# A change to a kernel

A Trainium2 kernel in raw Bass. Each change is traced through the code before it is run; then its result is given, and at the end why.

## The inputs

From the reference program:

~~~python
D_MODEL = 1024
BATCH = 1
SEQ = 512
DEPTH = 1
ATTN_HEADS = 8
ATTN_KV_HEADS = 2
ATTN_HEAD_DIM = 64
Q_PER_KV = ATTN_HEADS // ATTN_KV_HEADS
WINDOW = 128
ATTN_BLOCK = WINDOW
ATTN_WIDTH = ATTN_HEADS * ATTN_HEAD_DIM
KV_WIDTH = ATTN_KV_HEADS * ATTN_HEAD_DIM
HGRN_HEADS = 4
HGRN_KEY_DIM = 128
HGRN_VAL_DIM = 128
HGRN_WIDTH = HGRN_HEADS * HGRN_VAL_DIM
HGRN_KEY_WIDTH = HGRN_HEADS * HGRN_KEY_DIM
HGRN_CHUNK = 32
MIX_WIDTH = ATTN_WIDTH + HGRN_WIDTH
IN_SPLITS = [ATTN_WIDTH, KV_WIDTH, KV_WIDTH, HGRN_KEY_WIDTH, HGRN_KEY_WIDTH, HGRN_WIDTH, HGRN_WIDTH]
IN_WIDTH = sum(IN_SPLITS)
N_GROUPS = 4
EXPERTS_PER_GROUP = 8
N_EXPERTS = N_GROUPS * EXPERTS_PER_GROUP
TOP_K = 2
EXPERT_FF = D_MODEL // 4
NORM_EPS = 1e-6
NEG_INF = -1e30
CTX_LEN = 256
GRID_W = 64
SGU_WIDTH = 1024
SGU_GROUPS = 8
SGU_GROUP_DIM = SGU_WIDTH // SGU_GROUPS
CHUNK = 128
TINY_DIM = 64
ATTN_BLOCK_2 = 128
ROPE_BASE = 10000.0
NA_HEADS = 16
NA_HEAD_DIM = 32
NA_WIDTH = NA_HEADS * NA_HEAD_DIM
def setup_inputs(seed=0):
    out = dict(first_inputs(seed))
    for name, value in second_inputs(seed + 1).items():
        if name != "x":
            out[name + "_2"] = value
    return out
def setup_inputs(seed=0):
    import zlib
    import numpy as np
    out = dict(_drawn_inputs(seed))
    spreads = {}
    factors = {'ln1_pre': 2.955,
     'ln1_post': 3.207,
     'ln2_post': 13.303,
     'attn_out_norm': 3.31,
     'hgrn_lb': 8.0,
     'hgrn_out_norm': 3.701,
     'b_router_group': 8.0,
     'b_router_expert': 3.698,
     'b_in_2': 15.474,
     'sgu_ln_b_2': 82.647,
     'na_rpb_2': 29.793,
     'attn_sinks': 8.0,
     'ctx_2': 25.84,
     'b_ada_2': 3.023,
     'sgu_ln_g_2': 9.554,
     'sgu_b_s_2': 9.303,
     'c_ctx_2': 6.795,
     'tiny_w_o_2': 3.37,
     'b_router_2': 3.001}
    for name, (base, spread) in spreads.items():
        noise = np.random.default_rng([zlib.crc32(name.encode()), seed]).standard_normal(out[name].shape)
        drawn = base * np.exp(spread * noise) if base else spread * noise
        out[name] = __import__('jax').numpy.asarray(drawn.astype(out[name].dtype))
    for name, factor in factors.items():
        out[name] = (out[name] * factor).astype(out[name].dtype)
    return out
~~~

## The kernel

This version passes the check below. Parts that the changes do not touch are left out, as marked.

~~~python
import concourse.bass as bass
from concourse import mybir
from contextlib import ExitStack
F32 = mybir.dt.float32
F32R = mybir.dt.float32r
BF16 = mybir.dt.bfloat16
I32 = mybir.dt.int32
U32 = mybir.dt.uint32
ALU = mybir.AluOpType
ACT = mybir.ActivationFunctionType
AXX = mybir.AxisListType.X
EPS = 1e-6
# ... lines 13 to 26 left out
        self.make, self.counting, self.sems, self.stages = make, True, {}, []
    def sem(self, name):
        if self.counting:
            return None
        if name not in self.sems:
            self.sems[name] = self.make(name)
        return self.sems[name]
class Stage:
    def __init__(self, book, name):
        self.book, self.name, self.at, self.count = book, name, {}, {}
        book.stages.append(self)
    def up(self, who, *key, by=1):
        self.count[who] = self.count.get(who, 0) + by
        if self.book.counting:
            assert key not in self.at, (self.name, key)
            self.at[key] = (who, self.count[who])
        assert self.at[key] == (who, self.count[who])
        return self.book.sem(f"{self.name}_{who}"), by
    def to(self, *key):
        if self.book.counting:
            return None, 0
        who, value = self.at[key]
        return self.book.sem(f"{self.name}_{who}"), value
# ... lines 50 to 52 left out
    def wait_ge(self, sem, value):
        if sem is not None and self.seen.get(id(sem), 0) < value:
            self.eng.wait_ge(sem, value)
            self.seen[id(sem)] = value
class Slot:
    def __init__(self, ring, at, ap, free, name):
        self.ring, self.at, self.ap, self.free, self.name = ring, at, ap, free, name
    def up(self):
        return self.ring.stage.up(f"slot{self.ring.lane.get(self.at, self.at)}", *self.name, by=16)
    @property
    def landed(self):
        return self.ring.stage.to(*self.name)
class Ring:
    def __init__(self, book, name, bufs):
        self.book, self.bufs, self.stage, self.table, self.lane = book, list(bufs), Stage(book, name), {}, {}
        self.reset()
    def reset(self):
        self.until = [[] for _ in self.bufs]
        self.order = list(range(len(self.bufs)))
    def turn(self, stage, key, out, order=None):
        order = self.order if order is None else order
        at = order.pop(0)
        order.append(at)
        free = [st.to(*key) for st, key in self.until[at]]
        self.until[at] = [(stage, out)]
        self.table[(stage.name, key)] = at
        return Slot(self, at, self.bufs[at], free, (stage.name,) + key)
    def of(self, stage, *key):
        at = self.table.get((stage.name, key), 0) if self.book.counting else self.table[(stage.name, key)]
        return Slot(self, at, self.bufs[at], None, (stage.name,) + key)
def cut(ap, k):
    return ap.rearrange("p (a b) -> p a b", a=k)
def bc(ap, shape):
    return ap.broadcast_to(shape)
def build(nc, a, out):
    ctx = ExitStack()
    with ctx:
        book = Book(lambda name: ctx.enter_context(nc.semaphore(name)))
        ARENA = 53000
        A_AT = (nc.sbuf_base + 63) // 64 * 64
        A = nc.alloc_sbuf_tensor_at("arena", [128, ARENA], F32, offset=A_AT)
        psum = [ctx.enter_context(nc.psum_tensor(f"ps{i}", [128, 512], F32))[:, :] for i in range(8)]
        banks = Ring(book, "bank", psum)
        top = [0]
        def mem(n, at=None):
            if at is None:
                at = top[0]
                top[0] += n
            assert at + n <= ARENA
            return A[:, at:at + n]
        def tensor_at(name, n, dt, word):
            return nc.alloc_sbuf_tensor_at(name, [128, n], dt, offset=A_AT + 4 * word)[:, :]
        def dram(name, shape):
            return nc.dram_tensor(name, shape, F32, kind="Internal").ap()
        NS = 6
        slots = [mem(2048) for _ in range(NS)]
        X_AT = top[0]
        X = mem(4096)
        HT_AT = top[0]
        HT = mem(4096)
        ACC_AT = top[0]
        ACC = mem(4096)
        SCR_AT = top[0]
        SCR = mem(4096)
# ... lines 117 to 121 left out
        ident = mem(128)
# ... lines 123 to 152 left out
        LOW = top[0] = (top[0] + 15) // 16 * 16
# ... lines 154 to 160 left out
        MORE1 = [HT_AT, HT_AT + 2048, SCR_AT, ACC_AT, ACC_AT + 2048]
# ... lines 162 to 168 stand in the diff
                     tensor_at(f"wl{tag}{q}", 1024, F32R, at + 2048 * q + 1024)) for q in range(2)]
        def pair_tiles(tag, hi_at, lo_at):
            return [[tensor_at(f"{tag}{n}{k}", 512, F32R, o + 512 * k) for k in range(8)]
                    for n, o in (("hi", hi_at), ("lo", lo_at))]
        HP1 = pair_tiles("h1", HT_AT, ACC_AT)
        W1S = halves("a", SCR_AT)
# ... lines 175 to 179 left out
        at = LOW
# ... lines 181 to 185 left out
        def stage(name):
            return Stage(book, name)
# ... lines 188 to 190 left out
        def pe_mm(pe, pairs, o, start=True, stop=True, check=False):
            for i, (l, r) in enumerate(pairs):
                z = pe.matmul(o, l, r, start=start and i == 0, stop=stop and i == len(pairs) - 1, skip_group_check=check)
            return z
# ... lines 195 to 207 left out
        def pe_turn(pe, w, st, tag, k, srcs, out, nt=4, order=None):
# ... lines 209 to 214 left out
        def sp_weight(sp, w, st, i, src, n, out, order=None):
            s = ring.turn(st, ("w", i), out, order)
            for f in s.free:
                w.wait_ge(*f)
            sp.dma_start(s.ap[:, 0:n], src).then_inc(*s.up())
        def act_hi(act, w, st, i, q, W, n, need=()):
# ... lines 221 to 228 left out
        def dve_lo(dve, w, st, i, q, W, n):
# ... lines 230 to 232 left out
            hi, lo = (v[:, 0:n // 2] for v in W[q])
            dve.tensor_tensor(lo, s.ap[:, q * (n // 2):(q + 1) * (n // 2)], hi.bitcast(F32), ALU.subtract).then_inc(
                *st.up("dve", "lo", i, q))
        def three(st, mv):
            (sh, sl), (mh, ml) = st, mv
            return [(sh, mh), (sh, ml), (sl, mh)]
        def pe_feat(pe, w, st, i, q, js, W, H, n=2048, order=None):
            wh, wl = (cut(v[:, 0:n // 2], 4) for v in W[q])
            w.wait_ge(*st.to("lo", i, q))
            for j in js:
# ... lines 243 to 247 left out
                pairs = []
# ... lines 249 to 252 left out
        def pe_tokm(pe, w, st, i, q, c0, c1, W, H, bias=None, n=2048, order=None, between=None, need=None):
            wh, wl = (cut(v[:, 0:n // 2], 4) for v in W[q])
# ... lines 255 to 293 left out
        ADA = [(a["ada1"], MOD1, bada1, 1), (a["ada2"], MOD2, bada2, 2)]
# ... lines 295 to 307 left out
        def sp_ada(sp, w, n, order=None):
# ... lines 309 to 346 left out
        def dve_ada(dve, w, n):
            layer, sec, half = PAIRS[n]
            _, MOD, bias, width = ADA[layer]
# ... lines 350 to 357 left out
        def dve_spread(dve, w, st, tag, layer, sec, G, need=()):
            dve_diag(dve, w, st, tag, layer, sec, G, need)
            dve_spread_rows(dve, w, st, tag, G)
        def dve_diag(dve, w, st, tag, layer, sec, G, need=()):
            _, MOD, _, width = ADA[layer]
# ... lines 363 to 374 left out
        def pe_spread(pe, w, st, tag, G, order=None):
# ... lines 376 to 413 left out
        def act_norm_split(act, w, st, G, S, H, ks):
            w.wait_ge(*st.to("G", ks[0] // 4))
            for k in ks:
                if k % 2 == 0:
# ... lines 418 to 420 left out
                    act.activation(split_full(k), banks.of(st, "n", "T", k).ap, ACT.Identity, bias=S[:, k:k + 1],
                                   scale=G[:, k:k + 1]).then_inc(*st.up("act", "full", k))
                w.wait_ge(*st.to("full", k))
                act.activation(H[0][k], split_full(k), ACT.Copy).then_inc(*st.up("act", "hhi", k))
        def dve_scale_cols(dve, w, st, key, layer, sec, j, g, dst):
            _, MOD, _, width = ADA[layer]
            w.wait_ge(*ada.to(*mod_of(layer, sec)))
# ... lines 428 to 434 stand in the diff
            dve.memset(ones_b, 1.0).then_inc(*cst.up("dve", "bf", 0))
            dve.tensor_copy(ltri_b, ltri).then_inc(*cst.up("dve", "bf", 1))
            for v in range(2):
                dve.tensor_scalar(cut(iotaD[:, 128 * v:128 * v + 128], 2), bc(iota128[:, 64 * v:64 * v + 64].unsqueeze(1), [128, 2, 64]),
                                  1.0, None, ALU.add).then_inc(*cst.up("dve", "slots", v))
            for t in range(4):
                dve.memset(TOKC[:, t, 1:2], 256.0 * t - 1024.0).then_inc(*cst.up("dve", "tile", t))
                dve.tensor_scalar(TOKC[:, t, 0:1], p, 2.0, None, ALU.mult).then_inc(*cst.up("dve", "tok", t))
            dve.tensor_scalar(KHC[:, 1:2], p, 64.0, -1.0, ALU.is_ge, ALU.mult).then_inc(*cst.up("dve", "h", 0))
# ... lines 444 to 452 left out
        V = cut(take(512), 4)
# ... lines 454 to 458 left out
        PT = cut(slots[5], 16)
        LBR = take(1024)
        KD = cut(take(2048), 4)
# ... lines 462 to 468 stand in the diff
            for i, (dst, src) in enumerate(((ALB, a["alibi"]), (LBR[:, 0:512], row("attn_norm")),
                                            (LBR[:, 512:1024], row("hgrn_norm")))):
                pool.dma_start(dst, src).then_inc(*ld.up("alb", "alb", i, by=16))
        def dve_floor(dve, w):
# ... lines 473 to 475 left out
            dve.tensor_tensor(e0, lb2[:, 0:4], lbm, ALU.subtract).then_inc(*w1.up("dve", "e0"))
            dve.tensor_tensor(e1, lb2[:, 4:8], lbm, ALU.subtract).then_inc(*w1.up("dve", "e1"))
# ... lines 478 to 496 left out
        at1, hg, wo = stage("at"), stage("hg"), stage("wo")
# ... lines 498 to 1023 left out
        n2 = stage("n2")
        RB, TB1, MB1 = [0, 1, 2, 3], [4, 5], [6]
        def pe_rows_tile(pe, w, st, lhs, t):
            for half in range(2):
                b = banks.turn(st, ("r", t, half), ("y", t, half), RB)
                for f in b.free:
                    w.wait_ge(*f)
                for i in (2 * half, 2 * half + 1):
                    s = ring.of(st, "w", i)
                    w.wait_ge(*s.landed)
                    wv = cut(s.ap, 8)
                    z = pe_mm(pe, [(lhs[:, k, t * 128:(t + 1) * 128], wv[:, k, :]) for k in range(8)],
                              b.ap[:, i % 2 * 256:(i % 2 + 1) * 256])
                z.then_inc(*st.up("pe", "r", t, half))
        def pe_tile_turn(pe, w, st, t, xn, nt=4):
# ... lines 1039 to 1057 left out
        def pe_tile_major(pe, w, st, t, halves=range(2)):
# ... lines 1059 to 1120 left out
        def act_tile_major(act, w, st, t, H, halves=range(2)):
# ... lines 1122 to 1203 left out
        at = LOW + 1024
# ... lines 1205 to 1297 left out
        def act_router1(act, w):
# ... lines 1299 to 1301 left out
            w.wait_ge(*n2.to("ez"))
# ... lines 1303 to 1308 stand in the diff
        YBALL = take(512 * NY)
        YB = [YBALL[:, 512 * i:512 * i + 512] for i in range(NY)]
# ... lines 1311 to 1317 stand in the diff
        LTMP, LPL, LROW = take(8), take(2), take(2).bitcast(I32)
        DSP = take(1024)
        at = (at + 15) // 16 * 16
# ... lines 1321 to 1323 left out
        WREST = [take(256) for _ in range(2)]
# ... lines 1325 to 1328 left out
        assert at <= ARENA
        class Experts:
            def __init__(self, tag, E, V, K, S, mask, maskr, weights, H, gu, dn, Y):
                self.tag, self.E, self.V, self.K, self.S = tag, E, V, K, S
# ... lines 1333 to 1341 stand in the diff
                    v = DSP[:, used[0]:used[0] + n]
# ... lines 1343 to 1347 left out
                self.oe, self.sta, self.pad, self.base, self.b1, self.pairs = (tk(1) for _ in range(6))
                self.tab, self.tabB, self.nov = tk(128).bitcast(I32), tk(128), tk(1).bitcast(I32)
                self.RW = RWT[:, 0:24 * E].rearrange("p (t e j) -> p t e j", t=4, j=6)
# ... lines 1351 to 1357 stand in the diff
                    self.lpb = [tensor_at(f"lpb{j}", 512, BF16, X_AT + 3584 + 256 * j) for j in range(2)]
# ... lines 1359 to 1492 left out
        def dve_rows(dve, w, x, q):
# ... lines 1494 to 1498 left out
            dve.tensor_scalar(s1, GI[:, 2 * q:2 * q + 2], float(x.K), x.KH, ALU.mult, ALU.add).then_inc(*st.up("dve", "s1", q))
            w.wait_ge(*st.to("s1", q))
            dve.tensor_tensor(SI[:, 2 * q:2 * q + 2], s1, v[:, :, 2], ALU.add).then_inc(*st.up("dve", "si", q))
# ... lines 1502 to 1513 stand in the diff
            pool.indirect_dma_start(x.Y, bass.IndirectOffsetOnAxis(ap=SI[:, u:u + 1], axis=0), YB[u % NY], None,
                                    bounds_check=1024 * x.K - 1, oob_is_err=False).then_inc(
                *x.st.up(f"yo{u % NY}", "yo", u, by=16))
        def pe_xrows(pe, w, x, e):
            for v in range(x.V):
                u = x.V * e + v
                b = banks.turn(x.st, ("xt", u), ("xe", u), BX)
                for f in b.free:
# ... lines 1522 to 1538 stand in the diff
                if i < 2:
                    s = ring.turn(x.st, ("gu", e, i), ("g", e, 0) if x.V == 1 and i == 0 else ("g", e))
# ... lines 1541 to 1557 left out
                flags[e] = pe.value_load(x.big[0:1, e:e + 1], min_val=0, max_val=1)
        def pe_gate(pe, w, x, e):
# ... lines 1560 to 1566 stand in the diff
            for f in b.free:
                w.wait_ge(*f)
            w.wait_ge(*s0.landed)
            w.wait_ge(*st.to("xe", x.V * e))
            if x.V == 1:
                pe_gate_part(pe, b.ap, X[:, 0:512], wk, range(4), 0).then_inc(*st.up("pe", "g", e, 0))
                w.wait_ge(*s1.landed)
                pe_gate_part(pe, b.ap, X[:, 0:512], wk, range(4, 8), 0).then_inc(*st.up("pe", "g", e))
                return
            w.wait_ge(*s1.landed)
            w.wait_ge(*st.to("xe", 2 * e + 1))
            with pe.If(flags[e] > 0):
# ... lines 1579 to 1585 stand in the diff
            return pv[:, :, 0, :], pv[:, :, 1, :], cut(H, 2)
        def act_gate(act, w, x, e):
            g, _, hv = gate_views(x, e)
            w.wait_ge(*x.st.to("g", e))
            if e >= 2:
                w.wait_ge(*x.st.to("ht", e - 2))
            act.activation(hv, g, ACT.Silu).then_inc(*x.st.up("act", "silu", e))
        def dve_gate(dve, w, x, e):
            _, u, hv = gate_views(x, e)
            w.wait_ge(*x.st.to("silu", e))
            dve.tensor_tensor(hv, hv, u, ALU.mult).then_inc(*x.st.up("dve", "h", e))
        def pe_hidden(pe, w, x, e):
            b = banks.turn(x.st, ("ht", e), ("hte", e), [5])
            for f in b.free:
# ... lines 1600 to 1613 stand in the diff
                    z = pe.matmul(b[64 * h:64 * h + 64, :], T[:, s * 128 + 64 * j:s * 128 + 64 * j + 64],
                                  wv[:, j, h * 512:h * 512 + 512], start=j == 0, stop=j == 1, tile_position=(0, 64 * h))
            return z
# ... lines 1617 to 1623 stand in the diff
                    w.wait_ge(*f)
            w.wait_ge(*s.landed)
            w.wait_ge(*st.to("hte", e))
            if x.V == 2:
                with pe.If(flags.pop(e) > 0):
                    pe_down_part(pe, bs[1].ap, T, wv, 1)
            pe_down_part(pe, bs[0].ap, T, wv, 0).then_inc(*st.up("pe", "d", e))
# ... lines 1631 to 1742 left out
                    dve_ctx(dve, w, e)
# ... lines 1744 to 1753 stand in the diff
                    for v in range(x.V):
                        pool_gather(pool, w, x, x.V * (e + ahead) + v)
# ... lines 1756 to 1759 left out
        def sp_experts(sp, w, x, lo, hi):
            for e in range(lo, hi):
                sp_expert(sp, w, x, e)
        class Further:
# ... lines 1764 to 1770 stand in the diff
        LXT, LG0, LG1, LNI, LHT, LD = range(6)
# ... lines 1772 to 1806 left out
        def further_fetch(pool, x, n):
            return pool.indirect_dma_start(x.lxg[n], None, x.H, bass.IndirectOffsetOnAxis(ap=LIX[n][0], axis=0),
                                           bounds_check=1023, oob_is_err=False)
# ... lines 1810 to 1813 left out
        def last_user(x, ring_length, n):
            return max(u for u in range(x.V * x.E) if u % ring_length == n)
# ... lines 1816 to 1853 left out
        def pool_further_fetches(pool, w, x, L):
# ... lines 1855 to 1861 stand in the diff
                for n in range(2):
                    further_fetch(pool, x, n).then_inc(L.sem(f"xg{n}"), 16)
        def dve_further(dve, w, x, L):
            w.wait_ge(*x.st.to("d", x.S - 1))
            if book.counting:
                return
            n = turns(dve, x)
            sp_, sa, sv = L.sem("pe"), L.sem("act"), L.sem("dve")
# ... lines 1870 to 1945 left out
        def pool_further(pool, w, x, L):
# ... lines 1947 to 1951 left out
            if not book.counting:
                for j in range(2):
                    pool.indirect_dma_start(x.lyb[j], None, x.H, bass.IndirectOffsetOnAxis(ap=GI[:, 0:1], axis=0),
                                            bounds_check=1023, oob_is_err=False).then_inc(L.sem(f"yo{j}"), 16)
# ... lines 1956 to 1961 left out
                            pool.sem_inc(L.sem("mark"), 1)
                            further_fetch(pool, x, j).then_inc(L.sem(f"xg{j}"), 16)
                            pool.wait_ge(sv, v_at(i, j, LY))
                            pool.sem_inc(L.sem("mark"), 1)
# ... lines 1966 to 1969 left out
                    pool.sem_inc(L.sem("mark"), 1)
# ... lines 1971 to 2010 left out
                        sp.sem_inc(L.sem("mark"), 1)
# ... lines 2012 to 2081 left out
        xa = Experts("a", 32, 1, 2, 32, m1v, M1, w1v, H1, a["egu1"], a["ed1"], Y1)
# ... lines 2083 to 2086 left out
        def sp_more(x, at, until):
            ring.order.insert(at[0], at[1])
            ring.until[at[1]] = until
        CTXJ, CTXS = [13, 14, 4, 11, 12], [4, 5, NS + 7, NS + 8, NS + 7]
        def sp_ctx(sp, w, c):
# ... lines 2092 to 2094 left out
                w.wait_ge(*f)
# ... lines 2096 to 2108 stand in the diff
                    ring.order.remove(CX)
# ... lines 2110 to 2150 left out
        at = LOW
# ... lines 2152 to 2155 left out
        HC_AT = at
# ... lines 2157 to 2159 left out
        TT_AT = at
# ... lines 2161 to 2165 left out
        BIN_AT = at
# ... lines 2167 to 2180 left out
        NQ = cut(ACC[:, 0:2048], 4)
# ... lines 2182 to 2239 left out
        def act_l2(act, w):
# ... lines 2241 to 2279 left out
            for i in (11, 12):
                for j in range(2):
                    c = (2 * (i - 9) + j) % 4
                    w.wait_ge(*w2.to(*(("ctx", i) if j else ("ctx0", i))))
                    act.activation(NKC[:, c, :], banks.of(w2, "ck", i, j).ap[:, 0:256], ACT.Identity,
                                   bias=binc[:, 8 + 2 * (i - 9) + j:9 + 2 * (i - 9) + j]).then_inc(*w2.up("act", "ckout", i, j))
# ... lines 2286 to 2349 left out
        w2 = stage("w2")
# ... lines 2351 to 2357 left out
        def sp_w2(sp, w):
            ring.order[:] = [0, 1]
            for i in range(23):
                sp_weight(sp, w, w2, i, SRC2[i], width2(i), ("lo", i, 1))
                if i == 0:
                    sp_ctx(sp, w, 4)
                if i >= 15:
                    name, src, n = ("a", a["wupa"], 2048) if i < 19 else ("b", a["wupb"], 1024)
                    c = (i - 15) % 4
                    s = ring.turn(w2, ("up", name, c), ("up", name, c, 1))
# ... lines 2368 to 2373 stand in the diff
        def dve_lo2(dve, w, i):
            for q in range(2):
                dve_lo(dve, w, w2, i, q, W2S, width2(i))
        def pe_w2_feat(pe, w, i):
            for q in range(2):
                pe_feat(pe, w, w2, i, q, (0, 1), W2S, HP2).then_inc(*w2.up("pe", "mm", i, q))
        def pe_w2_tokm(pe, w, i, m, bias, need=None, order=None):
            for q in range(2):
                pe_tokm(pe, w, w2, i, q, 0, m, W2S, HP2, bias, width2(i), order, need=need).then_inc(*w2.up("pe", "mm", i, q))
# ... lines 2383 to 2392 left out
        def pe_ctx_tokm(pe, w, i):
            wv = ctx_weights(w, i)
# ... lines 2395 to 2398 left out
        def pe_ctx_feat(pe, w, i, js=range(2)):
            wv = ctx_weights(w, i)
# ... lines 2401 to 2404 left out
        def pe_ctx_tiny(pe, w):
            wv = ctx_weights(w, 4)
# ... lines 2407 to 2419 left out
        def act_v(act, w):
            for i in range(5):
                act_hi2(act, w, i + 1)
                if i < 4:
                    w.wait_ge(*w2.to("mm", i, 1))
# ... lines 2425 to 2427 left out
        def dve_v(dve, w):
            for i in range(5):
                dve_lo2(dve, w, i + 1)
            w.wait_ge(*w2.to("mm", 4, 1))
            for tp in range(2):
# ... lines 2433 to 2439 stand in the diff
            sn = rope[:, 128:256].rearrange("p (t a i) -> p t a i", t=4, a=2)
# ... lines 2441 to 2444 left out
            for q in range(2):
# ... lines 2446 to 2448 left out
                if q:
                    w.wait_ge(*ro.to("turned", 0, 1))
                dve.tensor_tensor(p1, x1, cs, ALU.mult).then_inc(*ro.up("dve", "x1c", q))
                dve.tensor_tensor(p2, x2, sn, ALU.mult).then_inc(*ro.up("dve", "x2s", q))
                w.wait_ge(*ro.to("x2s", q))
                dve.tensor_tensor(o1, p1, p2, ALU.subtract).then_inc(*ro.up("dve", "turned", q, 0))
                w.wait_ge(*ro.to("turned", q, 0))
                dve.tensor_tensor(p1, x2, cs, ALU.mult).then_inc(*ro.up("dve", "x2c", q))
# ... lines 2457 to 2465 stand in the diff
        def pe_u(pe, w):
            UB[:], TS[:], TT_[:] = [0, 1, 2, 3], [4, 5], [6, 7]
            for i in range(5, 9):
                for q in range(2):
                    for j in range(2):
                        z = pe_feat(pe, w, w2, i, q, (j,), W2S, HP2, order=UB)
                        if j:
                            z.then_inc(*w2.up("pe", "mm", i, q))
# ... lines 2474 to 2713 left out
                dve.tensor_tensor(UT[:, g, :], UT[:, g, :], banks.of(sg, "mm", g).ap, ALU.mult).then_inc(*sg.up("dve", "oa", g))
# ... lines 2715 to 2727 left out
        VB = small[:, 88:92]
# ... lines 2729 to 2755 left out
        def dve_qkv(dve, w):
            w.wait_ge(*sg.to("mm", 7))
            for i in range(9, 15):
# ... lines 2759 to 2761 left out
                if i == 13:
                    w.wait_ge(*w2.to("vb"))
                    dve.tensor_copy(VB, banks.of(w2, "vb").ap[:, 0:4]).then_inc(*w2.up("dve", "vbout"))
        na = stage("na")
        NG = 16
# ... lines 2767 to 2773 stand in the diff
        def queries(rs, c, m, s=0):
            return NQ[rs, c, 128 * m:128 * m + 128] if m < MIXED else NQ[rs, c, 384 + 64 * s:448 + 64 * s]
# ... lines 2776 to 2787 left out
        MA = cut(X, 8)
# ... lines 2789 to 2809 left out
        def pool_na(pool, w):
            nb = a["nabias"].rearrange("h q n -> q h n")
            for n in range(NG):
# ... lines 2813 to 2817 left out
                at_ = 0
# ... lines 2819 to 2921 left out
        def pe_part(pe, w, n):
            b_, j, step = part(n)
            i, js = 15 + b_, slice(j * 128, (j + 1) * 128)
            if step < 2:
                q = step
                wh, wl = (cut(v, 4) for v in W2S[q])
# ... lines 2928 to 2932 left out
                pairs = []
# ... lines 2934 to 2978 left out
        def act_exponent(act, w, n, r):
            P, st = P8[4 * (n % 2) + r], stN[n % 2]
            w.wait_ge(*na.to("low", n, r))
            act.activation(P, P, ACT.Exp, bias=st[0][:, r:r + 1], scale=-1.0, accum_out=st[1][:, r:r + 1]).then_inc(
                *na.up("act", "exp", n, r))
        def act_turned(act, w, n, r):
            w.wait_ge(*na.to("t", n, r))
            if n >= 2:
                w.wait_ge(*na.to("o", n - 2))
            act.activation(PT8[4 * (n % 2) + r], banks.of(na, "t", n, r).ap, ACT.Copy).then_inc(*na.up("act", "pt", n, r))
# ... lines 2989 to 2995 stand in the diff
                if n:
                    act_gate_a(act, w, 2 * n - 1)
                for r in range(4 if n < NG else 0):
# ... lines 2999 to 3032 left out
        def dve_na(dve, w):
            dve.tensor_scalar(HB8, binc[:, 16:24], 0.5, None, ALU.mult).then_inc(*w2.up("dve", "halved"))
            for n in range(NG):
# ... lines 3036 to 3043 left out
                if n:
# ... lines 3045 to 3076 stand in the diff
                    c = 2 * i + j
                    w.wait_ge(*w2.to("mm", 19 + i, 1))
                    if c >= 2:
# ... lines 3080 to 3089 stand in the diff
                    w.wait_ge(*w2.to("up", "b", i, j))
# ... lines 3091 to 3098 stand in the diff
                elif i == 1:
                    dve_diag(dve, w, v2, "gf", 1, 5, GFF)
                elif i == 2:
                    dve_spread_rows(dve, w, v2, "gm", GMX)
# ... lines 3103 to 3122 stand in the diff
                    pe_tile_router(pe, w, n3, wr2, 64, t - 2, ("sc",))
# ... lines 3124 to 3129 left out
        at = LOW + 64
# ... lines 3131 to 3137 left out
        def act_v2(act, w):
            for t in range(4):
                if t:
                    act_tile_cols(act, w, n3, t - 1, G2, S2, h_cols)
                act_tile_norm(act, w, n3, t, v2.to("x", t), x3, acc3)
# ... lines 3143 to 3145 left out
            for t in range(4):
# ... lines 3147 to 3152 stand in the diff
            dve.tensor_copy(S2, m2[:, 24:32, 0]).then_inc(*n3.up("dve", "S"))
            for t in range(4):
                for half in range(2):
                    c = slice(512 * half, 512 * half + 512)
                    w.wait_ge(*v2.to("r", t, half))
                    dve.tensor_tensor(acc3[:, t, c], banks.of(v2, "r", t, half).ap, GMX[:, c], ALU.mult).then_inc(
                        *v2.up("dve", "y", t, half))
                w.wait_ge(*v2.to("y", t, 1))
# ... lines 3161 to 3189 left out
        xb = Experts("b", 64, 2, 8, 56, m2k, M2, w2v, H2, a["egu2"], a["ed2"], Y2)
# ... lines 3191 to 3201 left out
        def pe_sh(pe, w):
# ... lines 3203 to 3205 left out
            for j in range(2):
                for q in range(2):
# ... lines 3208 to 3213 left out
                    wv = cut(ss[q].ap, 8)
# ... lines 3215 to 3308 left out
        def dve_finish(dve, w, t):
# ... lines 3310 to 3321 left out
            for half in range(2):
                c = slice(512 * half, 512 * half + 512)
# ... lines 3324 to 3330 stand in the diff
            pool_experts(pool, w, xb, fb, xb.S, xb.E)
# ... lines 3332 to 3403 left out
        book.counting = False
        for st in book.stages:
# ... lines 3406 to 3410 left out
        def _(eng):
            pe_program(eng)
        @block.scalar
        def _(eng):
            act_program(eng)
        @block.vector
        def _(eng):
            dve_program(eng)
        @block.gpsimd
        def _(eng):
            pool_program(eng)
        @block.sync
        def _(eng):
# ... lines 3424 to 3435 left out
        e, _, n = w.shape
# ... lines 3437 to 3535 left out
~~~

## The check

Each version is built for the chip and then run in the instruction-level simulator with its race detector on. The run must end, and the outputs must be finite and agree with the reference within bounds. A version can fail by a data race, a semaphore race, a deadlock, NaN or inf, wrong values, a read of memory that it has not written, or a refusal by the build. The simulator fills memory that was never written with NaN and refuses most reads of bytes that still belong to an earlier tile. The race detector takes semaphore waits and drains, with what follows from them, as order. Queue order serves between TensorE's matmuls and transposes, except in the row-tile case below; on another engine it does not order a compute instruction's write after an earlier compute instruction's read, whatever the distance. It also counts as data races, when nothing orders them, two engines on one PSUM bank and 32-partition quadrant, reads included; two matmuls from different row tiles of one tiling mode into one bank and quadrant; and two Pool instructions in which different Q7 cores both read or both write the same 16 partitions, the cores being counted from each operand's start partition. A wait on an engine's compute instruction covers its earlier compute instructions. Most reads of SBUF or PSUM bytes last written under another tensor's name are refused, padding included.

## Change 1, to the kernel above

~~~diff
--- before.py
+++ after.py
@@ -162,7 +162,7 @@
         MORE2 = [HT_AT, HT_AT + 2048, SCR_AT]
         LATER = [LOW + 32, LOW + 2080, LOW + 4128, LOW + 14336]
         LAST = SCR_AT + 2048
-        ring = Ring(book, "ring", slots + [A[:, o:o + 2048] for o in MORE1 + LATER + [LAST, LOW + 32, LOW + 3624, LOW + 10792]])
+        ring = Ring(book, "ring", slots + [A[:, o:o + 2048] for o in MORE1 + LATER + [LAST, LOW + 32]])
         ring.lane = {NS + 5: NS, NS + 6: NS + 1, NS + 7: NS + 2, NS + 8: NS + 3}
         def halves(tag, at):
             return [(tensor_at(f"wh{tag}{q}", 1024, F32R, at + 2048 * q),
@@ -428,7 +428,7 @@
             w.wait_ge(*ld.to(*VECS))
             sc = cut(MOD, 48)[:, sec * 8:(sec + 1) * 8, j] if width > 1 else MOD[:, sec * 8:(sec + 1) * 8]
             dve.scalar_tensor_tensor(dst, sc, 1.0, g, ALU.add, ALU.mult).then_inc(*st.up("dve", key))
-        cst = stage("cst")
+        cst = w1 = stage("w1")
         def dve_consts(dve, w):
             w.wait_ge(*ld.to(*ROWS))
             p = eidx[:, 64:65]
@@ -462,7 +462,6 @@
         LG, B3, E3 = (cut(slots[i], 4) for i in (3, 4, 5))
         DC = small[:, 104:168].rearrange("p (h n) -> p h n", h=4)
         lbm, e0, e1, lb, oml = (small[:, 16 + 4 * i:20 + 4 * i] for i in range(5))
-        w1 = stage("w1")
         win1 = a["win1"]
         NJ1 = 11
         def pool_rows1(pool, w):
@@ -1303,6 +1302,7 @@
             act.activation(ez, ez, ACT.Exp).then_inc(*n2.up("act", "e exp"))
         at = LOW + 2600
         XBALL = take(2048)
+        XB = [XBALL[:, 1024 * i:1024 * i + 1024] for i in range(2)]
         HB = [take(256) for _ in range(2)]
         TB = [take(256) for _ in range(2)]
         NY = 6
@@ -1311,7 +1311,6 @@
         NX = 8
         XGALL = take(512 * NX)
         XG = [XGALL[:, 512 * i:512 * i + 512] for i in range(NX)]
-        HTB1 = mem(512, LOW + 2080)
         GI, SI, WS = take(128).bitcast(I32), take(128).bitcast(I32), take(128)
         S0T, S1T = [take(2) for _ in range(2)], [take(2) for _ in range(2)]
         LIX = [(take(1).bitcast(I32), take(1), take(1).bitcast(I32), take(1)) for _ in range(2)]
@@ -1333,9 +1332,6 @@
                 self.F = S if S == E else S - 3
                 self.mask, self.maskr, self.weights, self.H, self.gu, self.dn, self.Y = mask, maskr, weights, H, gu, dn, Y
                 self.NP, self.per = E * V // 2, 2 // V
-                self.NX = NX if V == 2 else NX // 2
-                self.XB = [XBALL[:, 512 * V * i:512 * V * i + 512 * V] for i in range(2)]
-                self.HB, self.TB = (HB, TB) if V == 2 else ([HTB1[:, o + 128 * i:o + 128 * i + 128] for i in range(2)] for o in (0, 256))
                 self.st = stage("x" + tag)
                 used = [0]
                 def tk(n):
@@ -1351,7 +1347,7 @@
                 self.KH = KHC[:, 0:1] if K == 8 else KHC[:, 1:2]
                 if S == E:
                     self.lxg, self.lyb, self.lpb = XG[0:2], YB[2:4], [v[:, 0:512] for v in PBT[0:2]]
-                    self.lxb, self.lhb, self.ltb = ([v[:, 0:n] for v in b] for b, n in ((self.XB, 512), (self.HB, 128), (self.TB, 128)))
+                    self.lxb, self.lhb, self.ltb = ([v[:, 0:n] for v in b] for b, n in ((XB, 512), (HB, 128), (TB, 128)))
                 else:
                     self.lxg, self.lyb, self.lxb = ([X[:, o + 512 * j:o + 512 * j + 512] for j in range(2)] for o in (0, 1024, 2048))
                     self.lhb, self.ltb = ([X[:, o + 128 * j:o + 128 * j + 128] for j in range(2)] for o in (3072, 3328))
@@ -1502,12 +1498,12 @@
             dve.tensor_reduce(WS[:, 2 * q:2 * q + 2], v[:, :, 3:6], AXX, ALU.add).then_inc(*st.up("dve", "ws", q))
         def pool_gather(pool, w, x, u):
             w.wait_ge(*x.st.to("gi", u // 2))
-            if u < x.NX:
+            if u < NX:
                 w.wait_ge(*x.st.to("clear"))
             else:
-                w.wait_ge(*x.st.to("xt", u - x.NX))
-            pool.indirect_dma_start(XG[u % x.NX], None, x.H, bass.IndirectOffsetOnAxis(ap=GI[:, u:u + 1], axis=0),
-                                    bounds_check=1023, oob_is_err=False).then_inc(*x.st.up(f"xg{u % x.NX}", "xg", u, by=16))
+                w.wait_ge(*x.st.to("xt", u - NX))
+            pool.indirect_dma_start(XG[u % NX], None, x.H, bass.IndirectOffsetOnAxis(ap=GI[:, u:u + 1], axis=0),
+                                    bounds_check=1023, oob_is_err=False).then_inc(*x.st.up(f"xg{u % NX}", "xg", u, by=16))
         def pool_scatter(pool, w, x, u):
             w.wait_ge(*x.st.to("y", u))
             w.wait_ge(*x.st.to("si", u // 2))
@@ -1522,17 +1518,17 @@
                     w.wait_ge(*f)
                 w.wait_ge(*x.st.to("xg", u))
                 for c in range(4):
-                    z = pe.transpose(b.ap[:, c * 128:(c + 1) * 128], XG[u % x.NX][:, c * 128:(c + 1) * 128], ident)
+                    z = pe.transpose(b.ap[:, c * 128:(c + 1) * 128], XG[u % NX][:, c * 128:(c + 1) * 128], ident)
                 z.then_inc(*x.st.up("pe", "xt", u))
         def act_xrows(act, w, x, e):
             u = x.V * e
             w.wait_ge(*x.st.to("xt", u))
             if e >= 2:
                 w.wait_ge(*x.st.to("g", e - 2))
-            act.activation(x.XB[e % 2][:, 0:512], banks.of(x.st, "xt", u).ap, ACT.Copy).then_inc(*x.st.up("act", "xe", u))
+            act.activation(XB[e % 2][:, 0:512], banks.of(x.st, "xt", u).ap, ACT.Copy).then_inc(*x.st.up("act", "xe", u))
             if x.V == 2:
                 w.wait_ge(*x.st.to("xt", u + 1))
-                act.activation(x.XB[e % 2][:, 512:1024], banks.of(x.st, "xt", u + 1).ap, ACT.Copy).then_inc(
+                act.activation(XB[e % 2][:, 512:1024], banks.of(x.st, "xt", u + 1).ap, ACT.Copy).then_inc(
                     *x.st.up("act", "xe", u + 1))
         def sp_expert(sp, w, x, e, parts=range(3)):
             for i in parts:
@@ -1560,7 +1556,7 @@
             st = x.st
             s0, s1 = ring.of(st, "gu", e, 0), ring.of(st, "gu", e, 1)
             w0, w1_ = cut(s0.ap, 4), cut(s1.ap, 4)
-            X = x.XB[e % 2]
+            X = XB[e % 2]
             b = banks.turn(st, ("g", e), ("h", e), BG)
             def wk(k):
                 return (w0 if k < 4 else w1_)[:, k % 4, :]
@@ -1579,7 +1575,7 @@
                 pe_gate_part(pe, b.ap, X[:, 512:1024], wk, range(8), 1)
             pe_gate_part(pe, b.ap, X[:, 0:512], wk, range(8), 0).then_inc(*st.up("pe", "g", e))
         def gate_views(x, e):
-            b, H = banks.of(x.st, "g", e).ap, x.HB[e % 2]
+            b, H = banks.of(x.st, "g", e).ap, HB[e % 2]
             if x.V == 1:
                 return b[:, 0:128], b[:, 128:256], H[:, 0:128]
             pv = b.rearrange("p (s g f) -> p s g f", s=2, g=2)
@@ -1600,14 +1596,14 @@
                 w.wait_ge(*f)
             w.wait_ge(*x.st.to("h", e))
             for v in range(x.V):
-                z = pe.transpose(b.ap[:, v * 128:(v + 1) * 128], x.HB[e % 2][:, v * 128:(v + 1) * 128], ident)
+                z = pe.transpose(b.ap[:, v * 128:(v + 1) * 128], HB[e % 2][:, v * 128:(v + 1) * 128], ident)
             z.then_inc(*x.st.up("pe", "ht", e))
         def dve_hidden(dve, w, x, e):
             n = 128 * x.V
             w.wait_ge(*x.st.to("ht", e))
             if e >= 2:
                 w.wait_ge(*x.st.to("d", e - 2))
-            dve.tensor_copy(x.TB[e % 2][:, 0:n], banks.of(x.st, "ht", e).ap[:, 0:n]).then_inc(*x.st.up("dve", "hte", e))
+            dve.tensor_copy(TB[e % 2][:, 0:n], banks.of(x.st, "ht", e).ap[:, 0:n]).then_inc(*x.st.up("dve", "hte", e))
         def pe_down_part(pe, b, T, wv, s):
             for j in range(2):
                 for h in range(2):
@@ -1617,7 +1613,7 @@
         def pe_down(pe, w, x, e):
             st = x.st
             s = ring.of(st, "dn", e)
-            wv, T = cut(s.ap, 2), x.TB[e % 2]
+            wv, T = cut(s.ap, 2), TB[e % 2]
             bs = [banks.turn(st, ("dv", x.V * e + v), ("y", x.V * e + v), BY) for v in range(x.V)]
             for b in bs:
                 for f in b.free:
@@ -1744,10 +1740,10 @@
         def pool_clear(pool, w, x, need):
             for key in need:
                 w.wait_ge(*key)
-            pool.memset(XGALL[:, 0:512 * x.NX], 0.0).then_inc(*x.st.up("pool", "clear"))
+            pool.memset(XGALL, 0.0).then_inc(*x.st.up("pool", "clear"))
         def pool_experts(pool, w, x, L, lo, hi):
-            ahead = x.NX // x.V
-            for u in range(x.NX if lo == 0 else 0):
+            ahead = NX // x.V
+            for u in range(NX if lo == 0 else 0):
                 pool_gather(pool, w, x, u)
             for e in range(lo, hi):
                 if e + ahead < x.E:
@@ -1764,7 +1760,7 @@
             def __init__(self, x):
                 self.x, self.st = x, stage("f" + x.tag)
             def sem(self, name):
-                return book.sem(f"l{self.x.tag}_{name}")
+                return book.sem("mark" if name == "mark" else f"l{self.x.tag}_{name}")
             def slots(self):
                 return [ring.of(self.st, "w", q).ap for q in range(6)]
         KP, KA, KV, PRE, PREV = 6, 2, 11, 13, 1
@@ -1855,7 +1851,7 @@
             w.wait_ge(*L.st.to("gi", 1))
             if x.S == x.E:
                 for n in range(2):
-                    w.wait_ge(*x.st.to("xt", last_user(x, x.NX, n)))
+                    w.wait_ge(*x.st.to("xt", last_user(x, NX, n)))
             else:
                 w.wait_ge(*cb.to("base", 3))
             if not book.counting:
@@ -2096,13 +2092,11 @@
             sp.dma_start(s.ap[:, 0:width2(i)], SRC2[i]).then_inc(*s.up())
         def sp_xa(sp, w):
             for i in (3, 4):
-                sp_more(xa, (i - 3, NS + i), [(w1, ("mm", 10, 1))])
-            for i in (11, 12):
-                sp_more(xa, (i - 7, NS + i), [(wo, ("gated", "T", 3))])
+                sp_more(xa, (NS + i - 3, NS + i), [(w1, ("mm", 10, 1))])
             for i in (0, 1, 2):
-                sp_more(xa, (NS + i + 4, NS + i), [(n2, ("hrows", 3)), (n2, ("tm", 3, 1)), (xa.st, ("xg", 0))])
-            sp_more(xa, (NS + 4, NS + 10), [(n2, ("w", 3))])
-            sp_more(xa, (NS + 8, NS + 9), [(n2, ("hrows", 3)), (n2, ("tm", 3, 1)), (xa.st, ("xg", 0))])
+                sp_more(xa, (NS + i + 2, NS + i), [(n2, ("hrows", 3)), (n2, ("tm", 3, 1)), (xa.st, ("xg", 0))])
+            sp_more(xa, (NS + 2, NS + 10), [(n2, ("w", 3))])
+            sp_more(xa, (NS + 6, NS + 9), [(n2, ("hrows", 3)), (n2, ("tm", 3, 1)), (xa.st, ("xg", 0))])
             for e in range(xa.E):
                 sp_expert(sp, w, xa, e)
                 if e == 5:
@@ -2368,6 +2362,10 @@
                     for f in s.free:
                         w.wait_ge(*f)
                     sp.dma_start(s.ap[:, 0:n], src[c]).then_inc(*s.up())
+                if i == 19:
+                    for c in range(2):
+                        ring.until[NS + 5 + c] = [(w2, ("up", "a", 3, 1))]
+                        sp_weight(sp, w, v2, c, a["wout2"][c], 2048, ("r", 3, 0), [NS + 5 + c])
         def act_hi2(act, w, i):
             for q in range(2):
                 act_hi(act, w, w2, i, q, W2S, width2(i))
@@ -2433,7 +2431,7 @@
                 dve.tensor_copy(TT[:, 2 * tp:2 * tp + 2, :], cut(banks.of(w2, "t", 4, tp).ap[:, 0:384], 2)).then_inc(
                     *w2.up("dve", "tout", 4, tp))
             dve_rope(dve, w)
-        ro = stage("ro")
+        ta = ro = lnst = stage("ta")
         RO = [PBUF[0][:, 0:256], PBUF[0][:, 256:512]]
         def dve_rope(dve, w):
             cs = rope[:, 0:128].rearrange("p (t a i) -> p t a i", t=4, a=2)
@@ -2457,9 +2455,7 @@
                 dve.tensor_tensor(p2, x1, sn, ALU.mult).then_inc(*ro.up("dve", "x1s", q))
                 w.wait_ge(*ro.to("x1s", q))
                 dve.tensor_tensor(o2, p1, p2, ALU.add).then_inc(*ro.up("dve", "turned", q, 1))
-        lnst = stage("ln")
         s1, mu, s2, r2 = (small[:, 4 * i:4 * i + 4] for i in range(4))
-        ta = stage("ta")
         stat = [small[:, 64 + 4 * i:68 + 4 * i] for i in range(3)]
         WST = JUNK
         UB, TS, TT_ = [0, 1, 2, 3], [4, 5], [6, 7]
@@ -2767,7 +2763,7 @@
         NBUF = [SCR[:, 2048:4096], A[:, TT_AT:TT_AT + 2048]]
         P8 = [mem(512, free_at + 512 * i) for i in range(8)]
         PT8 = [mem(512, o + 512 * i) for o in (free_at + 4096, HC_AT) for i in range(4)]
-        OBT = NQ
+        OBH, OBL = ([tensor_at(f"{n}{c}", 512, F32R, o + 512 * c) for c in range(4)] for n, o in (("obh", ACC_AT), ("obl", ACC_AT + 2048)))
         NS_, NT_, NO_, NG_ = [0, 1, 2, 3], [4, 5], [6], [7]
         RS = 32 ** -0.5
         QCOL, MIXED, STRIP = (0, 24, 48), 3, (0, 4, 2)
@@ -2989,7 +2985,11 @@
         def act_values(act, w, c):
             w.wait_ge(*na.to("o", 4 * c + 3))
             w.wait_ge(*w2.to("vbout"))
-            act.activation(OBT[:, c, :], banks.of(na, "o", c).ap, ACT.Identity, bias=VB[:, c:c + 1]).then_inc(*na.up("act", "ob", c))
+            act.activation(OBH[c], banks.of(na, "o", c).ap, ACT.Identity, bias=VB[:, c:c + 1]).then_inc(*na.up("act", "ob hi", c))
+        def dve_values(dve, w, c):
+            w.wait_ge(*na.to("ob hi", c))
+            dve.scalar_tensor_tensor(OBL[c], banks.of(na, "o", c).ap, VB[:, c:c + 1], OBH[c].bitcast(F32), ALU.add,
+                                     ALU.subtract).then_inc(*na.up("dve", "ob", c))
         def act_na(act, w):
             w.wait_ge(*w2.to("ctx", 14))
             for n in range(NG + 1):
@@ -3045,32 +3045,75 @@
                     dve_split_rest(dve, w, 2 * n - 1)
                 else:
                     dve_value_rows(dve, w, (4, 5))
+                if n > 4 and n % 4 == 1:
+                    dve_values(dve, w, n // 4 - 1)
                 dve_scaled(dve, w, n, 0)
                 dve_lowest(dve, w, n, 3)
                 for r in range(1, 4):
                     dve_scaled(dve, w, n, r)
                 dve_split_rest(dve, w, 2 * n)
             dve_gate_a(dve, w, 2 * NG - 1)
-        MT = cut(SCR, 8)
-        SG = [A[:, BIN_AT + 512 * i:BIN_AT + 512 * i + 512] for i in range(2)]
+            dve_values(dve, w, 3)
+        MTHI = cut(tensor_at("mthi", 4096, F32R, SCR_AT), 8)
+        MTLO = cut(tensor_at("mtlo", 4096, F32R, LOW + 11424), 8)
+        UBHI = [cut(tensor_at(f"ubhi{i}", 1024, F32R, o), 4) for i, o in enumerate((TT_AT, LOW + 15520))]
+        UBLO = cut(tensor_at("ublo", 1024, F32R, 0), 4)
+        WO_AT = [LATER[0], LATER[1], 2 * 2048, 3 * 2048]
+        WORAW = [tensor_at(f"woraw{i}", 2048, F32, o) for i, o in enumerate(WO_AT)]
+        WOHI = [tensor_at(f"wohi{i}", 2048, F32R, o) for i, o in enumerate((HC_AT, LOW + 9376, 4 * 2048, 5 * 2048))]
+        WOLO = [tensor_at(f"wolo{i}", 2048, F32R, o) for i, o in enumerate(WO_AT)]
+        SG = [tensor_at(f"gate{i}", 512, F32, BIN_AT + 512 * i) for i in range(2)]
         def pe_gates(pe, w):
             for i in range(4):
                 if i:
                     pe_w2_feat(pe, w, 19 + i)
                 if i == 2:
                     pe_spread(pe, w, v2, "gm", GMX)
-                s = ring.of(w2, "up", "b", i)
-                wb = cut(s.ap[:, 0:1024], 4)
                 for j in range(2):
                     js = slice(j * 128, (j + 1) * 128)
                     b = banks.turn(w2, ("ub", i, j), ("mb", i, j))
                     for f in b.free:
                         w.wait_ge(*f)
-                    w.wait_ge(*s.landed)
+                    w.wait_ge(*w2.to("ub lo", i))
                     w.wait_ge(*na.to("ob", 3))
-                    pe_mm(pe, [(wb[:, k, js], OBT[:, k, :]) for k in range(4)], b.ap).then_inc(*w2.up("pe", "up", "b", i, j))
+                    pairs = []
+                    for k in range(4):
+                        pairs += three((UBHI[i % 2][:, k, js], UBLO[:, k, js]), (OBH[k], OBL[k]))
+                    pe_mm(pe, pairs, b.ap).then_inc(*w2.up("pe", "up", "b", i, j))
+        def act_up_hi(act, w, i):
+            s = ring.of(w2, "up", "b", i)
+            w.wait_ge(*s.landed)
+            w.wait_ge(*na.to("o", NG - 1))
+            if i >= 2:
+                w.wait_ge(*w2.to("up", "b", i - 2, 1))
+            act.activation(UBHI[i % 2], cut(s.ap[:, 0:1024], 4), ACT.Copy).then_inc(*w2.up("act", "ub hi", i))
+        def dve_up_lo(dve, w, i):
+            s = ring.of(w2, "up", "b", i)
+            w.wait_ge(*s.landed)
+            w.wait_ge(*w2.to("ub hi", i))
+            assert book.counting or s.at == 0
+            dve.tensor_tensor(UBLO, cut(s.ap[:, 0:1024], 4), UBHI[i % 2].bitcast(F32), ALU.subtract).then_inc(
+                *w2.up("dve", "ub lo", i))
+        def act_out_hi(act, w, i):
+            s = ring.of(v2, "w", i)
+            w.wait_ge(*s.landed)
+            w.wait_ge(*na.to("o", NG - 1))
+            if i >= 2:
+                w.wait_ge(*w2.to("mm", 22, 1))
+            for q in range(2):
+                c = slice(1024 * q, 1024 * q + 1024)
+                act.activation(WOHI[i][:, c], WORAW[i][:, c], ACT.Copy).then_inc(*v2.up("act", "wo hi", i, q))
+        def dve_out_lo(dve, w, i):
+            s = ring.of(v2, "w", i)
+            w.wait_ge(*s.landed)
+            for q in range(2):
+                c = slice(1024 * q, 1024 * q + 1024)
+                w.wait_ge(*v2.to("wo hi", i, q))
+                dve.tensor_tensor(WOLO[i][:, c], WORAW[i][:, c], WOHI[i][:, c].bitcast(F32), ALU.subtract).then_inc(
+                    *v2.up("dve", "wo lo", i, q))
         def act_gates(act, w):
             for i in range(4):
+                act_up_hi(act, w, i)
                 if i < 3:
                     act_hi2(act, w, 20 + i)
                 for j in range(2):
@@ -3080,10 +3123,22 @@
                         w.wait_ge(*w2.to("mt", c - 2))
                     act.activation(SG[j], banks.of(w2, "f", 19 + i, j).ap, ACT.Sigmoid, bias=binc[:, 24 + c:25 + c]).then_inc(
                         *w2.up("act", "out", 19 + i, j))
+                if i < 2:
+                    act_out_hi(act, w, i)
+                w.wait_ge(*na.to("o", NG - 1))
+                for j in range(2):
+                    c = 2 * i + j
+                    w.wait_ge(*w2.to("merged", c))
+                    act.activation(MTHI[:, c, :], SG[j], ACT.Copy).then_inc(*w2.up("act", "mt hi", c))
+            for i in (2, 3):
+                act_out_hi(act, w, i)
         def dve_gates(dve, w):
             for i in range(4):
+                dve_up_lo(dve, w, i)
                 if i < 3:
                     dve_lo2(dve, w, 20 + i)
+                if i < 2:
+                    dve_out_lo(dve, w, i)
                 for j in range(2):
                     c = 2 * i + j
                     w.wait_ge(*w2.to("out", 19 + i, j))
@@ -3091,8 +3146,13 @@
                     dve.tensor_tensor(SG[j], SG[j], banks.of(w2, "ub", i, j).ap, ALU.mult).then_inc(*w2.up("dve", "mb", i, j))
                     w.wait_ge(*w2.to("mb", i, j))
                     w.wait_ge(*w2.to("ma", i, j))
-                    w.wait_ge(*na.to("o", NG - 1))
-                    dve.scalar_tensor_tensor(MT[:, c, :], MA[:, c, :], 0.5, SG[j], ALU.mult, ALU.add).then_inc(
+                    dve.scalar_tensor_tensor(SG[j], MA[:, c, :], 0.5, SG[j], ALU.mult, ALU.add).then_inc(
+                        *w2.up("dve", "merged", c))
+                w.wait_ge(*na.to("o", NG - 1))
+                for j in range(2):
+                    c = 2 * i + j
+                    w.wait_ge(*w2.to("mt hi", c))
+                    dve.tensor_tensor(MTLO[:, c, :], SG[j], MTHI[:, c, :].bitcast(F32), ALU.subtract).then_inc(
                         *w2.up("dve", "mt", c))
                 if i == 0:
                     dve_diag(dve, w, v2, "gm", 1, 2, GMX)
@@ -3103,20 +3163,35 @@
         v2, n3 = stage("v2"), stage("n3")
         GMX, GFF = MSA, GA
         def sp_v2(sp, w):
+            for i in (2, 3):
+                ring.until[i] = [(w2, ("mm", 22, 1))]
+                sp_weight(sp, w, v2, i, a["wout2"][i], 2048, ("r", 3, 1), [i])
             for i in (2, 3, 4, 5):
                 ring.order.append(i)
-                ring.until[i] = [(w2, ("mm", 22, 1))]
-            for i in range(4):
-                sp_weight(sp, w, v2, i, a["wout2"][i], 2048, ("r", 3, i // 2))
+                ring.until[i] = [(v2, ("r", 3, 1))]
             w.wait_ge(*w2.to("mt", 7))
             for t in range(4):
                 sp.dma_start(x3[:, t, :], XR[t * 128:(t + 1) * 128, :]).then_inc(*ld.up(f"x{t}", "xr", t, by=16))
+        def pe_out_tile(pe, w, t):
+            ts = slice(t * 128, (t + 1) * 128)
+            for half in range(2):
+                b = banks.turn(v2, ("r", t, half), ("y", t, half), RB)
+                for f in b.free:
+                    w.wait_ge(*f)
+                for i in (2 * half, 2 * half + 1):
+                    w.wait_ge(*v2.to("wo lo", i, 1))
+                for k in range(8):
+                    w.wait_ge(*w2.to("mt", k))
+                    for i in (2 * half, 2 * half + 1):
+                        wh, wl = cut(WOHI[i], 8), cut(WOLO[i], 8)
+                        z = pe_mm(pe, three((MTHI[:, k, ts], MTLO[:, k, ts]), (wh[:, k, :], wl[:, k, :])),
+                                  b.ap[:, i % 2 * 256:(i % 2 + 1) * 256], k == 0 and i % 2 == 0, k == 7, True)
+                z.then_inc(*v2.up("pe", "r", t, half))
         def pe_v2(pe, w):
             pe_spread(pe, w, v2, "gf", GFF)
-            w.wait_ge(*w2.to("mt", 7))
             RB[:], TB1[:], MB1[:] = [0, 1, 2, 3], [4, 5], [6, 0]
             for t in range(4):
-                pe_rows_tile(pe, w, v2, MT, t)
+                pe_out_tile(pe, w, t)
                 if t:
                     pe_tile_turn(pe, w, n3, t - 1, acc3)
                 if t >= 2:
@@ -3147,6 +3222,8 @@
                 act_tile_major(act, w, n3, t, H2)
         def dve_v2(dve, w):
             dve_spread_rows(dve, w, v2, "gf", GFF)
+            for i in (2, 3):
+                dve_out_lo(dve, w, i)
             w.wait_ge(*v2.to("gm", "G", 1))
             w.wait_ge(*w2.to("up", "b", 3, 1))
             dve_scale_cols(dve, w, n3, "G", 1, 4, 0, nffn, G2)
@@ -3324,7 +3401,7 @@
                 dve.scalar_tensor_tensor(x3[:, t, c], x3[:, t, c], r, FN[:, c], ALU.mult, ALU.mult).then_inc(
                     *cb.up("dve", "out", *((t,) if half else ("first",))))
         def pool_xb(pool, w):
-            pool_clear(pool, w, xb, [w2.to("mt", 7)])
+            pool_clear(pool, w, xb, [v2.to("r", 3, 1)])
             w.wait_ge(*n3.to("hrows", 3))
             pool_experts(pool, w, xb, fb, 0, xb.S)
             pool_further(pool, w, xb, fb)
~~~

### Trace

1. Inventory, in diff order.
   - The ring loses buffers 17 and 18 (LOW+3624, LOW+10792).
   - Stages `cst` and `w1` merge, and `ta`, `ro` and `lnst` merge.
   - `XB`, `HB`, `TB` and `NX` are shared by both expert layers, and `HTB1` goes.
   - `mark` becomes one semaphore.
   - `sp_xa` inserts its buffers at new positions.
   - `sp_w2` prefetches `wout2[0]` and `wout2[1]` into buffers 11 and 12.
   - `OBT` becomes `OBH`/`OBL` in ACC, with a new `dve_values`.
   - The gates are split into `MTHI/MTLO`, `UBHI/UBLO`, `WORAW/WOHI/WOLO`, and a named `SG`.
   - `sp_v2` loads buffers 2 and 3. `pe_out_tile` replaces `pe_rows_tile`. `pool_xb` waits on `v2` `("r", 3, 1)`.

2. Ring indices. Buffers 0 to 5 are `slots`, 6 to 10 are MORE1, 11 to 14 are LATER, 15 is LAST and 16 is LOW+32. Do any printed uses of 17 or 18 remain? Their only insertion loop, `for i in (11, 12)`, is deleted. `NS + 10` is 16, which still exists. The old insertion positions were 10, 11, 12, then 10, then 14. The new ones are 8, 9, 10, then 8, then 12, so each drops by two, matching the two missing buffers. Buffers 9 and 10 go in later and still wait for `w1` `("mm", 10, 1)`.

3. Expert buffers for V=1. XBALL starts at LOW+2600, HB and TB follow at LOW+4648 and LOW+5160, and YB takes 3072 words from LOW+5672. XG runs from LOW+8744 to LOW+12840. The clear covers all 4096 words, the first eight gathers wait on `clear`, and gather u waits for `xt` of u-8. At u=8 that is `xt` 0, the reader of XG[0]. At u=31 it is `xt` 23. `last_user(x, NX, n)` uses the same modulus. The `need` list for xa is not printed.

4. Semaphores of merged stages. `up` names each semaphore by stage and engine, and `Stage.up` asserts both that keys do not repeat and that the count agrees. Compute increments of one engine therefore keep a single count. The printed users of `mark` only increment it, and no printed wait reads it. Closed on the printed lines.

5. Prefetch of `wout2`. At i=19, c=0 and 1 give buffers 11 and 12 with `until` set to `("up", "a", 3, 1)`. Could SP wait for something that needs its own later load? `up a 3` was loaded at i=18 and weight 19 was issued before the wait, so no cycle appears in the printed lines. The addresses are LOW+32..2080 and LOW+2080..4128, exactly WO_AT[0] and WO_AT[1]. Buffers 2 and 3 start at words 4096 and 6144, which are WO_AT[2] and WO_AT[3].

6. The `UBLO` overlay at word 0. After `ring.order[:] = [0, 1]`, weights 0 to 14 alternate and weight 14 takes buffer 0. Weight 15 takes 1 and the first up takes 0. The alternation then holds: weight 22 takes 1 and up b 3 takes 0, so `s.at == 0` is met. The raw half is read as `s.ap`, in `arena`, by Activation and then by Vector. `UBLO` is written in place by Vector after `ub hi`. PE waits for `ub lo`, and the next load of buffer 0 waits for PE's `("up", name, c, 1)`. The raw reads use the same tensor that the DMA wrote.

7. `OBH` and `OBL`. Both are written under their own names, Activation first. Vector waits for `ob hi`, so their reads of the output bank are ordered. PE waits for `("ob", 3)`, and earlier Vector writes of `OBL` precede it. For two engines on one PSUM bank the Trainium skill page on PSUM asks for a semaphore guard, and this one is present.

8. `SG`, `MTHI`, `MTLO`. `gate{i}` is written by Activation's Sigmoid, then changed by Vector through `mb` and `merged`. Activation reads it after `merged`, and Vector reads it again after `mt hi`. The next Sigmoid waits for `("mt", c - 2)`. All of these accesses use the name `gate{i}`.

9. Output accumulation. In `pe_out_tile` only k=0 with even i starts the bank. Could odd i add to old sums? The Trainium skill page on PSUM says the first-matmul flag clears the written bits over the whole bank in the written quadrants. The odd half, on disjoint columns, therefore overwrites first and then accumulates. The two halves' sums survive.

10. `WORAW` writes. The load is `sp_weight(sp, w, v2, c, a["wout2"][c], 2048, ...)`, which executes `sp.dma_start(s.ap[:, 0:n], src)`. `s.ap` is `self.bufs[at]`. For buffer 11 that is `A[:, o:o + 2048]`, so all 2048 words per partition are written under `arena`. Buffers 2 and 3 come from `mem(2048)`, also a slice of `A`.

11. `WORAW` reads. `WORAW` is `tensor_at(f"woraw{i}", 2048, F32, o)`, and `tensor_at` calls `nc.alloc_sbuf_tensor_at` with a new name. That is a second tensor over the same bytes. Does any engine write it? The printed uses are two: Activation's `act.activation(WOHI[i][:, c], WORAW[i][:, c], ACT.Copy)`, where it is the input, and Vector's subtract, where it is an input again. No printed line writes a `woraw` tensor.

12. Can a wait or an intermediate write close this? `act_out_hi` for i=0 waits for `s.landed` and for `na` `("o", 15)`, then reads words 0 to 1023 of `woraw0`. The last writer is the DMA under `arena`. The waits order the bytes but leave the owning name unchanged. The check refuses most reads of bytes last written under another tensor's name. Contrast steps 6 and 8, where each reader uses the writer's name. The same mismatch recurs for i=1, 2 and 3.

13. Remaining places. `WOLO` is written in place after the matching `wo hi` and is read under its own name. Buffers 2 and 3 wait for `("mm", 22, 1)` and return to the ring with `("r", 3, 1)`. `pool_clear` for xb waits for the last output matmul, covering MTLO and WOHI[1] under XG. The block that starts `at = LOW + 64` for n3 could overlap WOLO[0] at LOW+32..2080, but its contents are left out and no fault is placed on it.

14. Weighing. The mismatch in steps 10 to 12 is reached on every schedule, at the first Activation read of `woraw0` in `act_gates`. The possible overlap at LOW+64 is unseen and would come later. The run is expected to stop at the `woraw0` read as a read of bytes belonging to another tensor. Some doubt remains because the separate F32 name looks chosen to suit the builder.

Verdict before the run: it reads memory that it has not written, or goes out of bounds (chance of passing: 36 in 100).

### Result

The version read memory that it had not written, or went out of bounds.

~~~text
RuntimeError: Attempt to read data for sbuf tensor woraw0_100 (id: 57) accessed memory that's potentially conflicting with
  - arena_49 (line 93, 
~~~

## Trying a fix

Steps 10 to 12 already found this. The refused reader `woraw0_100` is the `WORAW[0]` alias, and the conflicting writer `arena_49` is `A`, through which buffer 11 is loaded; the message is cut after line 93. Reading all four raw buffers through `A` restores one name.

~~~diff
--- before.py
+++ after.py
@@ -3060,5 +3060,5 @@
         UBLO = cut(tensor_at("ublo", 1024, F32R, 0), 4)
         WO_AT = [LATER[0], LATER[1], 2 * 2048, 3 * 2048]
-        WORAW = [tensor_at(f"woraw{i}", 2048, F32, o) for i, o in enumerate(WO_AT)]
+        WORAW = [A[:, o:o + 2048] for o in WO_AT]
         WOHI = [tensor_at(f"wohi{i}", 2048, F32R, o) for i, o in enumerate((HC_AT, LOW + 9376, 4 * 2048, 5 * 2048))]
         WOLO = [tensor_at(f"wolo{i}", 2048, F32R, o) for i, o in enumerate(WO_AT)]
~~~

Activation's copy and Vector's subtract now read under the name the DMA wrote, at unchanged addresses, for all four weights. The in-place `WOLO` write of half 0 leaves half 1 under `arena`, and each half waits for its `wo hi`. No space or semaphore count changes. The main risk is a hidden second fault: the left-out tiles after `at = LOW + 64` may overlay `WOLO[0]` while `pe_out_tile` still reads it. That keeps the chance moderate. Chance of passing: 66 in 100.

The patched version passed the check.

The run confirms the naming cause and shows no second fault in the simulator; the patched version was not run on a chip. The patch changes no address, transfer, wait or count, so the program does the same as before and only the check falls quiet. It gives up the separate `woraw` name, and no overlap. The forecast's worry about the tiles after `at = LOW + 64` was a guess at left-out lines.

## Why change 1 failed

The rule that decides the case is the check's own: most reads of bytes last written under another tensor's name are refused, Activation's copy of `woraw0` among them, and a semaphore wait does not change the name. The version before the change read these weights through `s.ap` in `pe_rows_tile`, so writer and reader shared one tensor. On a chip the read would find the landed weights: the Trainium skill's DMA page says that the full increment means the data has landed.

The trace in hindsight. The forecast was right. Steps 10 to 12 decided it and hold.

Step 2 is incomplete. "so each drops by two" holds for the five positions that it lists, but the list leaves out i=3 and 4, whose positions go from `i - 3`, 0 and 1, to `NS + i - 3`, 6 and 7. "Buffers 9 and 10 go in later" is true of that place in the order, although they are still the first `sp_more` calls in `sp_xa`. Neither point touches the fault.

Step 13 left open the block at `at = LOW + 64`, whose contents are left out. The patched version keeps it and passes, so the simulator finds no fault there. The doubt in step 14, that the separate name suits the builder, is settled by the message: the build accepted the name, and the run refused the read.

To carry over. When a change gives bytes a second tensor name, check that each reader uses the name under which those bytes were last written, whether a DMA or an engine wrote them, since a correct semaphore wait does not satisfy this checker's naming rule.
